# A change to a kernel

A Trainium2 kernel in Tile for eight cores. Each change is traced through the code before it is run; then its result is given, and at the end why.

## The inputs

From the reference program:

~~~python
D_MODEL = 1024
BATCH = 1
SEQ = 1024
DEPTH = 1
D_MIX = D_MODEL
D_POOL = D_MIX // 2
POOL_WINDOWS = (2, 4, 8, 16)
N_POOL_GROUPS = len(POOL_WINDOWS)
POOL_GROUP = D_POOL // N_POOL_GROUPS
HEAD_DIM = 64
D_ATTN = D_MIX - D_POOL
N_HEADS = D_ATTN // HEAD_DIM
N_KV_HEADS = 2
GQA_GROUP = N_HEADS // N_KV_HEADS
D_KV = N_KV_HEADS * HEAD_DIM
WINDOW = 128
BLOCK = 128
IN_WIDTHS = (D_POOL, D_POOL, D_ATTN, D_KV, D_KV, D_ATTN)
D_IN = sum(IN_WIDTHS)
EPS = 1e-6
NEG_INF = -1e30
kernel_name = "hybrid_pool_swa_sink_parallel_heads"
_drawn_inputs = setup_float32
def setup_float32(seed: int = 0) -> dict:
    key = jax.random.key(0)
    ks = jax.random.split(key, 9)
    x = jax.random.normal(ks[0], (BATCH, SEQ, D_MODEL), jnp.float32)
    w_in = jax.random.normal(ks[1], (DEPTH, D_MODEL, D_IN), jnp.float32) * D_MODEL ** -0.5
    pool_w = jax.random.normal(ks[2], (DEPTH, N_POOL_GROUPS, POOL_GROUP, POOL_GROUP), jnp.float32) * POOL_GROUP ** -0.5
    pool_scale = 1.0 + 0.1 * jax.random.normal(ks[3], (DEPTH, D_POOL), jnp.float32)
    attn_sinks = 0.5 * jax.random.normal(ks[4], (DEPTH, N_HEADS), jnp.float32)
    w_out = jax.random.normal(ks[5], (DEPTH, D_MIX, D_MODEL), jnp.float32) * D_MIX ** -0.5
    norm_pre = 1.0 + 0.1 * jax.random.normal(ks[6], (DEPTH, D_MODEL), jnp.float32)
    norm_post = 1.0 + 0.1 * jax.random.normal(ks[7], (DEPTH, D_MODEL), jnp.float32)
    return {"x": x, "w_in": w_in, "pool_w": pool_w, "pool_scale": pool_scale,
            "attn_sinks": attn_sinks, "w_out": w_out, "norm_pre": norm_pre, "norm_post": norm_post}
def setup_float32(seed=0):
    import zlib
    import numpy as np
    out = dict(_drawn_inputs(seed))
    spreads = {}
    factors = {'attn_sinks': 5.971}
    for name, (base, spread) in spreads.items():
        noise = np.random.default_rng([zlib.crc32(name.encode()), seed]).standard_normal(out[name].shape)
        drawn = base * np.exp(spread * noise) if base else spread * noise
        out[name] = __import__('jax').numpy.asarray(drawn.astype(out[name].dtype))
    for name, factor in factors.items():
        out[name] = (out[name] * factor).astype(out[name].dtype)
    return out
def setup_inputs():
    return {k: jnp.asarray(v).astype(jnp.bfloat16) for k, v in setup_float32(0).items()}
~~~

## The kernel

This version passes the check below. Lines that stand in the diff are not repeated here, as marked.

~~~python
import numpy as np
import ml_dtypes
import concourse.bass as bass
from concourse import mybir
from concourse.replica_groups import get_cc_xor_peer_info
BF = mybir.dt.bfloat16
F32 = mybir.dt.float32
# ... lines 8 to 55 stand in the diff
    wo = ins["w_out"][0].rearrange("(k p) c -> p k c", p=P)
    pw = ins["pool_w"][0].rearrange("g c d -> c g d")
    with (
        nc.allow_non_contiguous_dma(reason="small vectors"),
        tc.tile_pool(name="w", bufs=1) as wp,
        tc.tile_pool(name="ps", bufs=1, space=PSUM) as pp,
# ... lines 62 to 294 stand in the diff
                r = arm.logical % 8
# ... lines 296 to 302 stand in the diff
                        nc.sync.dma_start(out=out[0, q * P : (q + 1) * P, :], in_=gat[:, q, :])
                else:
                    peer = get_cc_xor_peer_info(arm.logical, r, node_id_4=arm.node_id_4)
                    cc.remote_dma(
                        gat[:, r, :], o_sb[:], remote_sem=cc.sems[r - 1],
                        pid=peer.peer_pid, routing_id=peer.peer_routing_id, dma_engine_mask=peer.peer_dma_mask,
                    )
~~~

## The check

Each version is built for the chip and then run in the instruction-level simulator with its race detector on. The run must end, and the outputs must be finite and agree with the reference within bounds. A version can fail by a data race, a semaphore race, a deadlock, NaN or inf, wrong values, a read of memory that it has not written, or a refusal by the build. The simulator fills memory that was never written with NaN and refuses most reads of bytes that still belong to an earlier tile. Tile gives a tile its slot at its first write; tiles of one tag take their slots in the order in which the code first writes them, while other ready work may be reordered; a deadlock over slots is found when the kernel is built.

## Change 1, to the kernel above

~~~diff
--- before.py
+++ after.py
@@ -8,48 +8,46 @@
 AF = mybir.ActivationFunctionType
 ALU = mybir.AluOpType
 PSUM = bass.MemoryType.PSUM
-POOL, SP = mybir.EngineType.Pool, mybir.EngineType.SP
+PE, ACT, DVE, POOL, SP = (
+    mybir.EngineType.PE,
+    mybir.EngineType.Activation,
+    mybir.EngineType.DVE,
+    mybir.EngineType.Pool,
+    mybir.EngineType.SP,
+)
 P = 128
 D = 1024
 KT = 8
 WINDOWS = (2, 4, 8, 16)
 EPS = 1e-6
 NEG = -1e30
-C_PC = 256
-NTAB = 256 + 4 * P
+NF = 4 + 8 + 1 + 64
 def input_shard_spec():
     return {}
 def _tables():
     i = np.arange(P)
-    tab = np.zeros((8, P, NTAB), np.float32)
-    pp = np.zeros((8, 32, 4 * P), np.float32)
-    f32 = np.zeros((P, 12), np.float32)
-    for r in range(8):
-        dist = i[:, None] + P - np.arange(2 * P)[None, :]
-        ok = (dist >= 0) & (dist < P)
-        if r == 0:
-            ok = ok & (np.arange(2 * P) >= P)[None, :]
-        tab[r, :, 0:256] = np.where(ok, -dist, NEG)
-        for j, w in enumerate(WINDOWS):
-            cnt = np.minimum(i + 1, w) if r == 0 else np.full(P, w)
-            band = ((i[:, None] <= i[None, :]) & (i[:, None] > i[None, :] - w)) / cnt[None, :]
-            tab[r, :, C_PC + j * P : C_PC + (j + 1) * P] = band - np.eye(P)
-            if r > 0:
-                prev = (i[:, None] - P > i[None, :] - w) / float(w)
-                pp[r, :, j * P : (j + 1) * P] = prev[96:128]
+    dist = i[:, None] + P - np.arange(2 * P)[None, :]
+    ok = (dist >= 0) & (dist < P)
+    ok0 = ok & (np.arange(2 * P) >= P)[None, :]
+    dm = np.stack([np.where(ok0 if r == 0 else ok, -dist, NEG) for r in range(8)])
+    f32 = np.zeros((8, P, NF), np.float32)
     for hd in range(8):
         slope = 2.0 ** -(hd + 1)
-        f32[:, 4 + hd] = slope
-        f32[64 * (hd % 2) : 64 * (hd % 2) + 64, hd // 2] = 0.125 / slope
-    return tab.astype(ml_dtypes.bfloat16), pp.astype(ml_dtypes.bfloat16), f32
+        f32[:, :, 4 + hd] = slope
+        f32[:, 64 * (hd % 2) : 64 * (hd % 2) + 64, hd // 2] = 0.125 / slope
+    f32[1:, :, 12] = 1.0
+    for j, w in enumerate(WINDOWS):
+        for r in range(8):
+            cnt = np.minimum(np.arange(16) + 1, w) if r == 0 else np.full(16, w)
+            f32[r, :, 13 + j * 16 : 13 + (j + 1) * 16] = (w / cnt)[None, :]
+    return dm.astype(ml_dtypes.bfloat16), f32
 def kernel(tc, ins, outs):
     nc = tc.nc
     x = ins["x"]
     out = outs[0]
-    tab_np, pp_np, f32_np = _tables()
+    dm_np, f32_np = _tables()
     t_id = nc.inline_tensor(np.eye(P, dtype=np.float32).astype(ml_dtypes.bfloat16), name="tab_id")
-    t_tab = nc.inline_tensor(tab_np, name="tab_tab")
-    t_pp = nc.inline_tensor(pp_np, name="tab_pp")
+    t_dm = nc.inline_tensor(dm_np, name="tab_dm")
     t_f32 = nc.inline_tensor(f32_np, name="tab_f32")
     xr = x[0]
     wi = ins["w_in"][0].rearrange("(k p) c -> p k c", p=P)
@@ -62,233 +60,344 @@
     ):
         def sb(shape, dt, name, **kw):
             return wp.tile(shape, dt, name=name, **kw)
+        def acc(shape, dt=F32):
+            return pp.tile(shape, dt, name="acc", bufs=4)
+        def tps(shape):
+            return pp.tile(shape, BF, name="tp", bufs=2)
+        def sc(shape):
+            return pp.tile(shape, F32, name="sc", bufs=2)
         ident = sb([P, P], BF, "ident")
-        vec = sb([12, P], BF, "vec")
-        gporow = sb([1, D], BF, "gporow")
+        rows = sb([1, 2 * D], BF, "rows")
+        psr = sb([4, P], BF, "psr")
         snk = sb([P, 8], BF, "snk")
-        f32 = sb([P, 12], F32, "f32")
-        nc.scalar.dma_start(out=ident[:], in_=t_id[:, :])
-        nc.scalar.dma_start(out=vec[0:8, :], in_=ins["norm_pre"][0].rearrange("(k p) -> k p", p=P))
-        nc.scalar.dma_start(out=vec[8:12, :], in_=ins["pool_scale"][0].rearrange("(k p) -> k p", p=P))
-        nc.gpsimd.dma_start(out=gporow[:], in_=ins["norm_post"][:, :])
-        nc.gpsimd.dma_start(out=snk[:], in_=ins["attn_sinks"][:, :].to_broadcast([P, 8]))
-        nc.gpsimd.dma_start(out=f32[:], in_=t_f32[:, :])
-        epsb = sb([P, 1], F32, "epsb")
-        scr = sb([P, 1], F32, "scr")
-        ones = sb([1, P], BF, "ones")
-        nc.vector.memset(epsb[:], EPS)
-        nc.vector.memset(ones[:], 1.0)
-        nc.scalar.activation(out=scr[:], in_=epsb[:], func=AF.Sqrt)
-        pid = nc.sync.partition_id()
         x2 = [sb([P, D], BF, f"x2_{b}") for b in range(2)]
-        nc.sync.dma_start(out=x2[1][:], in_=xr[bass.ds(pid * P, P), :])
-        nc.sync.dma_start(out=x2[0][:], in_=xr[bass.ds((pid + 7) % 8 * P, P), :])
+        ft = sb([P, NF], F32, "ft")
+        dm = sb([P, 256], BF, "dm")
         wkv = sb([P, KT, 256], BF, "wkv")
-        nc.sync.dma_start(out=wkv[:], in_=wi[:, :, 1536:1792])
         wq = [sb([P, KT, 256], BF, f"wq{i}") for i in range(2)]
-        for i in range(2):
-            nc.sync.dma_start(out=wq[i][:], in_=wi[:, :, 1024 + i * 256 : 1280 + i * 256])
-        tab = sb([P, NTAB], BF, "tab")
-        nc.sync.dma_start(out=tab[:], in_=t_tab[bass.ds(pid, 1), :, :].rearrange("o p c -> (o p) c"))
-        wu = [sb([P, 4, 512], BF, f"wu{i}") for i in range(2)]
-        for i in range(2):
-            nc.sync.dma_start(out=wu[i][:], in_=wi[:, 4 * i : 4 * i + 4, 0:512])
+        wu = [sb([P, KT, 256], BF, f"wu{i}") for i in range(2)]
+        wpg = [sb([P, KT, 256], BF, f"wpg{i}") for i in range(2)]
         wag = [sb([P, KT, 256], BF, f"wag{i}") for i in range(2)]
-        for i in range(2):
-            nc.sync.dma_start(out=wag[i][:], in_=wi[:, :, 1792 + i * 256 : 2048 + i * 256])
-        ppt = sb([P, 4 * P], BF, "ppt")
-        nc.sync.dma_start(out=ppt[96:128, :], in_=t_pp[bass.ds(pid, 1), :, :].rearrange("o p c -> (o p) c"))
         wgr = sb([P, 4, P], BF, "wgr")
-        nc.sync.dma_start(out=wgr[:], in_=pw)
-        wpg = [sb([P, KT, 256], BF, f"wpg{i}") for i in range(2)]
-        for i in range(2):
-            nc.sync.dma_start(out=wpg[i][:], in_=wi[:, :, 512 + i * 256 : 768 + i * 256])
         wos = [[sb([P, 4, 512], BF, f"wos{n}{kh}") for kh in range(2)] for n in range(2)]
-        for n in range(2):
-            for kh in range(2):
-                nc.sync.dma_start(out=wos[n][kh][:], in_=wo[:, kh * 4 : kh * 4 + 4, n * 512 : (n + 1) * 512])
-        vt = pp.tile([P, 12], BF, name="tp", bufs=2)
-        nc.tensor.transpose(out=vt[:], in_=vec[:], identity=ident[0:12, 0:12])
-        vcol = sb([P, 12], F32, "vcol")
-        nc.vector.tensor_copy(out=vcol[:], in_=vt[:])
-        gpo = sb([P, D], BF, "gpo")
-        for n in range(2):
-            gp_ = pp.tile([P, 512], F32, name="acc", bufs=4)
-            nc.tensor.matmul(gp_[:], lhsT=ones[:], rhs=gporow[:, n * 512 : (n + 1) * 512], start=True, stop=True)
-            nc.scalar.copy(out=gpo[:, n * 512 : (n + 1) * 512], in_=gp_[:])
-        nsk = sb([P, 8], F32, "nsk")
-        nc.vector.tensor_scalar(out=nsk[:], in0=snk[:], scalar1=-1.0, scalar2=None, op0=ALU.mult)
-        ss = sb([P, 2], F32, "ss")
-        sd = sb([P, 2], F32, "sd")
-        rstd = sb([P, 2], F32, "rstd")
-        junk = [sb([P, D], BF, f"junk{i}") for i in range(2)]
-        h2 = [sb([P, D], BF, f"h2_{b}") for b in range(2)]
-        nc.scalar.activation(out=junk[0][:], in_=x2[1][:], func=AF.Square, accum_out=ss[:, 1:2])
-        nc.vector.tensor_tensor_reduce(
-            out=junk[1][:], in0=x2[0][:], in1=x2[0][:], scale=1.0, scalar=0.0, op0=ALU.mult, op1=ALU.add,
-            accum_out=ss[:, 0:1],
-        )
-        nc.scalar.activation(out=sd[:], in_=ss[:], func=AF.Sqrt, scale=1.0 / D, bias=epsb[:])
-        nc.scalar.activation(out=scr[:], in_=sd[:, 0:1], func=AF.Tanh)
-        nc.vector.reciprocal(out=rstd[:], in_=sd[:])
-        hT = sb([P, KT, 256], BF, "hT")
-        for b in range(2):
-            nc.vector.tensor_scalar(out=h2[b][:], in0=x2[b][:], scalar1=rstd[:, b : b + 1], scalar2=None, op0=ALU.mult)
-        for k in range(KT):
-            tp = pp.tile([P, 256], BF, name="tp", bufs=2)
-            for b in range(2):
-                nc.tensor.transpose(out=tp[:, b * P : (b + 1) * P], in_=h2[b][:, k * P : (k + 1) * P], identity=ident[:])
-            if k % 2 == 0:
-                nc.vector.tensor_scalar(out=hT[:, k, :], in0=tp[:], scalar1=vcol[:, k : k + 1], scalar2=None, op0=ALU.mult)
-            else:
-                nc.scalar.activation(out=hT[:, k, :], in_=tp[:], func=AF.Copy, scale=vcol[:, k : k + 1])
-        kp = pp.tile([P, 256], F32, name="acc", bufs=4)
-        for k in range(KT):
-            nc.tensor.matmul(kp[:], lhsT=wkv[:, k, 0:P], rhs=hT[:, k, :], start=k == 0, stop=k == KT - 1)
-        kd = [sb([P, 256], BF, f"kd{i}") for i in range(2)]
-        nc.vector.tensor_copy(out=kd[0][0:64, :], in_=kp[0:64, :])
-        nc.scalar.copy(out=kd[0][64:128, :], in_=kp[0:64, :])
-        nc.vector.tensor_copy(out=kd[1][0:64, :], in_=kp[64:128, :])
-        nc.scalar.copy(out=kd[1][64:128, :], in_=kp[64:128, :])
-        vp = pp.tile([P, 2, P], F32, name="acc", bufs=4)
-        for b in range(2):
+        with tc.manual_schedule(engines={PE, ACT, DVE, POOL, SP}):
+            nc.scalar.dma_start(out=rows[:, 0:D], in_=ins["norm_pre"][:, :])
+            nc.scalar.dma_start(out=ident[:], in_=t_id[:, :])
+            nc.scalar.dma_start(out=rows[:, D : 2 * D], in_=ins["norm_post"][:, :])
+            nc.gpsimd.dma_start(out=psr[:], in_=ins["pool_scale"][0].rearrange("(k p) -> k p", p=P))
+            nc.gpsimd.dma_start(out=snk[:], in_=ins["attn_sinks"][:, :].to_broadcast([P, 8]))
+            pid = nc.sync.partition_id()
+            nc.sync.dma_start(out=x2[1][:], in_=xr[bass.ds(pid * P, P), :])
+            nc.sync.dma_start(out=x2[0][:], in_=xr[bass.ds((pid + 7) % 8 * P, P), :])
+            nc.sync.dma_start(out=ft[:], in_=t_f32[bass.ds(pid, 1), :, :].rearrange("o p c -> (o p) c"))
+            nc.sync.dma_start(out=wkv[:], in_=wi[:, :, 1536:1792])
+            nc.sync.dma_start(out=wq[0][:], in_=wi[:, :, 1024:1280])
+            nc.sync.dma_start(out=dm[:], in_=t_dm[bass.ds(pid, 1), :, :].rearrange("o p c -> (o p) c"))
+            nc.sync.dma_start(out=wq[1][:], in_=wi[:, :, 1280:1536])
+            for i in range(2):
+                nc.sync.dma_start(out=wu[i][:], in_=wi[:, :, i * 256 : i * 256 + 256])
+            for i in range(2):
+                nc.sync.dma_start(out=wpg[i][:], in_=wi[:, :, 512 + i * 256 : 768 + i * 256])
+            nc.sync.dma_start(out=wgr[:], in_=pw)
+            for i in range(2):
+                nc.sync.dma_start(out=wag[i][:], in_=wi[:, :, 1792 + i * 256 : 2048 + i * 256])
+            for n in range(2):
+                for kh in range(2):
+                    nc.sync.dma_start(out=wos[n][kh][:], in_=wo[:, kh * 4 : kh * 4 + 4, n * 512 : (n + 1) * 512])
+            epsb = sb([P, 1], F32, "epsb")
+            scr = sb([P, 1], F32, "scr")
+            ones = sb([1, P], BF, "ones")
+            wz = sb([P, 512], BF, "wz")
+            nc.vector.memset(wz[:], 0.0)
+            nc.vector.memset(epsb[:], EPS)
+            nc.vector.memset(ones[:], 1.0)
+            nc.scalar.activation(out=scr[:], in_=epsb[:], func=AF.Sqrt)
+            def warm(n):
+                for _ in range(n):
+                    wt = sc([P, 512])
+                    nc.tensor.matmul(wt[:], lhsT=wz[:, 0:P], rhs=wz[:], start=True, stop=True)
+            warm(5)
+            gpre = sb([P, D], BF, "gpre")
+            gpo = sb([P, D], BF, "gpo")
+            for n in range(2):
+                gp_ = acc([P, 512])
+                nc.tensor.matmul(gp_[:], lhsT=ones[:], rhs=rows[:, n * 512 : (n + 1) * 512], start=True, stop=True)
+                nc.vector.tensor_copy(out=gpre[:, n * 512 : (n + 1) * 512], in_=gp_[:])
+            gpp = []
+            for n in range(2):
+                gp_ = acc([P, 512])
+                nc.tensor.matmul(gp_[:], lhsT=ones[:], rhs=rows[:, D + n * 512 : D + (n + 1) * 512], start=True, stop=True)
+                gpp.append(gp_)
+            warm(6)
+            ss = sb([P, 2], F32, "ss")
+            sd = sb([P, 2], F32, "sd")
+            rstd = sb([P, 2], F32, "rstd")
+            rz = sb([P, 1], F32, "rz")
+            junk = [sb([P, D], BF, f"junk{i}") for i in range(2)]
+            xg = [sb([P, D], BF, f"xg{b}") for b in range(2)]
+            h2 = [sb([P, D], BF, f"h2_{b}") for b in range(2)]
+            hT = sb([P, KT, 256], BF, "hT")
+            for b in (1, 0):
+                nc.scalar.activation(out=junk[b][:], in_=x2[b][:], func=AF.Square, accum_out=ss[:, b : b + 1])
+                nc.scalar.activation(out=sd[:, b : b + 1], in_=ss[:, b : b + 1], func=AF.Sqrt, scale=1.0 / D, bias=epsb[:])
+                nc.vector.tensor_tensor(out=xg[b][:], in0=x2[b][:], in1=gpre[:], op=ALU.mult)
+            nc.scalar.activation(out=scr[:], in_=sd[:, 0:1], func=AF.Tanh)
+            for b in (1, 0):
+                nc.vector.reciprocal(out=rstd[:, b : b + 1], in_=sd[:, b : b + 1])
+                s_ = rstd[:, 1:2]
+                if b == 0:
+                    nc.vector.tensor_tensor(out=rz[:], in0=rstd[:, 0:1], in1=ft[:, 12:13], op=ALU.mult)
+                    s_ = rz[:]
+                tp = [tps([P, 4, P]) for _ in range(2)]
+                for n in range(2):
+                    sl = slice(n * 512, n * 512 + 512)
+                    nc.vector.tensor_scalar(out=h2[b][:, sl], in0=xg[b][:, sl], scalar1=s_, scalar2=None, op0=ALU.mult)
+                    for k in range(4):
+                        nc.tensor.transpose(
+                            out=tp[n][:, k, :], in_=h2[b][:, n * 512 + k * P : n * 512 + (k + 1) * P], identity=ident[:]
+                        )
+                nc.vector.tensor_copy(out=hT[:, 0:4, b * P : (b + 1) * P], in_=tp[0][:])
+                if b == 1:
+                    nc.vector.tensor_copy(out=hT[:, 4:8, b * P : (b + 1) * P], in_=tp[1][:])
+                else:
+                    nc.scalar.copy(out=hT[:, 4:8, b * P : (b + 1) * P], in_=tp[1][:])
+            nsk = sb([P, 8], F32, "nsk")
+            nc.vector.tensor_scalar(out=nsk[:], in0=snk[:], scalar1=-1.0, scalar2=None, op0=ALU.mult)
+            kde = [[sb([P, 256], BF, f"kd{g}{e}") for e in range(2)] for g in range(2)]
+            qT = [sb([P, P], BF, f"qT{t}") for t in range(4)]
+            s_sb = sb([P, 8, 256], F32, "s_sb")
+            prob = [sb([P, 256], BF, f"prob{i}") for i in range(8)]
+            mx = sb([P, 8], F32, "mx")
+            nm = sb([P, 8], F32, "nm")
+            se = sb([P, 8], F32, "se")
+            sx = sb([P, 8], F32, "sx")
+            rs = sb([P, 8], F32, "rs")
+            rinv = sb([P, 8], F32, "rinv")
+            kp = acc([P, 256])
             for k in range(KT):
-                nc.tensor.matmul(
-                    vp[:, b, :], lhsT=hT[:, k, b * P : (b + 1) * P], rhs=wkv[:, k, P:256], start=k == 0, stop=k == KT - 1
-                )
-        vh = sb([P, 2, P], BF, "vh")
-        nc.scalar.activation(out=vh[:], in_=vp[:], func=AF.Copy, scale=0.5)
-        qT = sb([P, 4, P], BF, "qT")
-        s_sb = sb([P, 8, 256], F32, "s_sb")
-        prob = sb([P, 8, 256], BF, "prob")
-        mx = sb([P, 8], F32, "mx")
-        nm = sb([P, 8], F32, "nm")
-        se = sb([P, 8], F32, "se")
-        sx = sb([P, 8], F32, "sx")
-        rs = sb([P, 8], F32, "rs")
-        rinv = sb([P, 8], F32, "rinv")
-        for g in range(2):
-            gs = slice(4 * g, 4 * g + 4)
-            for t in (2 * g, 2 * g + 1):
-                qp = pp.tile([P, P], F32, name="acc", bufs=4)
+                nc.tensor.matmul(kp[:], lhsT=wkv[:, k, 0:P], rhs=hT[:, k, :], start=k == 0, stop=k == KT - 1)
+            nc.vector.tensor_copy(out=kde[0][0][0:64, :], in_=kp[0:64, :])
+            nc.scalar.copy(out=kde[0][1][64:128, :], in_=kp[0:64, :])
+            def q_tile(t):
+                qp = acc([P, P])
                 for k in range(KT):
                     nc.tensor.matmul(
-                        qp[:], lhsT=wq[g][:, k, (t % 2) * P : (t % 2 + 1) * P], rhs=hT[:, k, P:256],
+                        qp[:], lhsT=wq[t // 2][:, k, (t % 2) * P : (t % 2 + 1) * P], rhs=hT[:, k, P:256],
                         start=k == 0, stop=k == KT - 1,
                     )
                 if t % 2 == 0:
-                    nc.vector.tensor_scalar(out=qT[:, t, :], in0=qp[:], scalar1=f32[:, t : t + 1], scalar2=None, op0=ALU.mult)
+                    nc.vector.tensor_scalar(out=qT[t][:], in0=qp[:], scalar1=ft[:, t : t + 1], scalar2=None, op0=ALU.mult)
                 else:
-                    nc.scalar.activation(out=qT[:, t, :], in_=qp[:], func=AF.Copy, scale=f32[:, t : t + 1])
-            for t in (2 * g, 2 * g + 1):
-                sp = pp.tile([P, 2, 256], F32, name="sc", bufs=2)
+                    nc.scalar.activation(out=qT[t][:], in_=qp[:], func=AF.Copy, scale=ft[:, t : t + 1])
+            def score(t):
+                sp = sc([P, 2, 256])
                 for e in range(2):
                     hd = 2 * t + e
                     eh = slice(64 * e, 64 * e + 64)
-                    nc.tensor.matmul(sp[:, e, :], lhsT=qT[eh, t, :], rhs=kd[g][eh, :], start=True, stop=True)
+                    nc.tensor.matmul(sp[:, e, :], lhsT=qT[t][eh, :], rhs=kde[t // 2][e][eh, :], start=True, stop=True)
+                for e in range(2):
+                    hd = 2 * t + e
                     nc.vector.tensor_tensor_reduce(
-                        out=s_sb[:, hd, :], in0=sp[:, e, :], in1=tab[:, 0:256], scale=f32[:, 4 + hd : 5 + hd],
+                        out=s_sb[:, hd, :], in0=sp[:, e, :], in1=dm[:], scale=ft[:, 4 + hd : 5 + hd],
                         scalar=-3.0e38, op0=ALU.add, op1=ALU.max, accum_out=mx[:, hd : hd + 1],
                     )
-            nc.vector.scalar_tensor_tensor(
-                out=nm[:, gs], in0=mx[:, gs], scalar=-1.0, in1=nsk[:, gs], op0=ALU.mult, op1=ALU.min
-            )
-            nc.vector.tensor_tensor(out=se[:, gs], in0=nm[:, gs], in1=nsk[:, gs], op=ALU.subtract)
-            for hd in range(4 * g, 4 * g + 4):
-                nc.scalar.activation(
-                    out=prob[:, hd, :], in_=s_sb[:, hd, :], func=AF.Exp, bias=nm[:, hd : hd + 1],
-                    accum_out=rs[:, hd : hd + 1],
-                )
-            nc.scalar.activation(out=sx[:, gs], in_=se[:, gs], func=AF.Exp)
-            nc.vector.tensor_tensor(out=rs[:, gs], in0=rs[:, gs], in1=sx[:, gs], op=ALU.add)
-            nc.vector.reciprocal(out=rinv[:, gs], in_=rs[:, gs])
-        ub = [sb([P, 512], BF, f"u{b}") for b in range(2)]
-        ups = [pp.tile([P, 512], F32, name="acc", bufs=4) for _ in range(2)]
-        for i in range(2):
+            def softmax_a(t):
+                ts_ = slice(2 * t, 2 * t + 2)
+                nc.vector.scalar_tensor_tensor(
+                    out=nm[:, ts_], in0=mx[:, ts_], scalar=-1.0, in1=nsk[:, ts_], op0=ALU.mult, op1=ALU.min
+                )
+                for hd in range(2 * t, 2 * t + 2):
+                    nc.scalar.activation(
+                        out=prob[hd][:], in_=s_sb[:, hd, :], func=AF.Exp, bias=nm[:, hd : hd + 1],
+                        accum_out=rs[:, hd : hd + 1],
+                    )
+            def softmax_b(g):
+                gs = slice(4 * g, 4 * g + 4)
+                nc.vector.tensor_tensor(out=se[:, gs], in0=nm[:, gs], in1=nsk[:, gs], op=ALU.subtract)
+                nc.scalar.activation(out=sx[:, gs], in_=se[:, gs], func=AF.Exp)
+            def softmax_c(g):
+                gs = slice(4 * g, 4 * g + 4)
+                nc.vector.tensor_tensor(out=rs[:, gs], in0=rs[:, gs], in1=sx[:, gs], op=ALU.add)
+                nc.vector.reciprocal(out=rinv[:, gs], in_=rs[:, gs])
+            q_tile(0)
+            q_tile(1)
+            nc.vector.tensor_copy(out=kde[1][0][0:64, :], in_=kp[64:128, :])
+            nc.scalar.copy(out=kde[1][1][64:128, :], in_=kp[64:128, :])
+            score(0)
+            score(1)
+            vp = acc([P, 2, P])
             for b in range(2):
-                for k in range(4 * i, 4 * i + 4):
-                    nc.tensor.matmul(
-                        ups[b][:], lhsT=hT[:, k, b * P : (b + 1) * P], rhs=wu[i][:, k % 4, :],
-                        start=k == 0, stop=k == KT - 1,
-                    )
-        nc.scalar.copy(out=ub[0][96:128, :], in_=ups[0][96:128, :])
-        nc.vector.tensor_copy(out=ub[1][:], in_=ups[1][:])
-        an = sb([P, 8, 64], BF, "an")
-        for g in range(2):
-            pt = pp.tile([P, 4, 2, P], BF, name="tp", bufs=2)
-            pT = sb([P, 4, 2, P], BF, "pT", bufs=2)
-            for j in range(4):
-                for c in range(2):
-                    nc.tensor.transpose(out=pt[:, j, c, :], in_=prob[:, 4 * g + j, c * P : (c + 1) * P], identity=ident[:])
-            nc.vector.tensor_copy(out=pT[:, 0:2], in_=pt[:, 0:2])
-            nc.scalar.copy(out=pT[:, 2:4], in_=pt[:, 2:4])
-            op = pp.tile([P, 4, 64], F32, name="sc", bufs=2)
-            for j in range(4):
-                for c in range(2):
-                    nc.tensor.matmul(
-                        op[:, j, :], lhsT=pT[:, j, c, :], rhs=vh[:, c, g * 64 : g * 64 + 64], start=c == 0, stop=c == 1
-                    )
-            nc.vector.tensor_tensor(
-                out=an[:, 4 * g : 4 * g + 4, :], in0=op[:],
-                in1=rinv[:, 4 * g : 4 * g + 4].unsqueeze(2).to_broadcast([P, 4, 64]), op=ALU.mult,
-            )
-        plp = pp.tile([P, 4, P], F32, name="acc", bufs=4)
-        for j in range(4):
-            js = slice(j * P, (j + 1) * P)
-            nc.tensor.matmul(plp[:, j, :], lhsT=ub[1][:, js], rhs=tab[:, C_PC + j * P : C_PC + (j + 1) * P], start=True, stop=False)
-            nc.tensor.matmul(plp[:, j, :], lhsT=ub[0][96:128, js], rhs=ppt[96:128, js], start=False, stop=True, tile_position=(96, 0))
-        pld = sb([P, 4, P], BF, "pld")
-        nc.scalar.activation(out=pld[:], in_=plp[:], func=AF.Copy, scale=0.5)
-        def gate(w, nm_):
-            sg = sb([P, 4, P], BF, "sg_" + nm_)
-            th = sb([P, 4, P], F32, "th_" + nm_)
-            gp = pp.tile([P, 4, P], F32, name="acc", bufs=4)
-            for t in range(4):
                 for k in range(KT):
                     nc.tensor.matmul(
-                        gp[:, t, :], lhsT=w[t // 2][:, k, (t % 2) * P : (t % 2 + 1) * P], rhs=hT[:, k, P:256],
+                        vp[:, b, :], lhsT=hT[:, k, b * P : (b + 1) * P], rhs=wkv[:, k, P:256],
                         start=k == 0, stop=k == KT - 1,
                     )
-            nc.scalar.activation(out=th[:], in_=gp[:], func=AF.Tanh, scale=0.5)
-            nc.vector.scalar_tensor_tensor(out=sg[:], in0=th[:], scalar=1.0, in1=gp[:], op0=ALU.add, op1=ALU.mult)
-            return sg
-        mixa = sb([P, 4, P], BF, "mixa")
-        mixp = sb([P, 4, P], BF, "mixp")
-        sg_a = gate(wag, "a")
-        at = pp.tile([P, 4, P], BF, name="tp", bufs=2)
-        for t in range(4):
-            nc.tensor.transpose(out=at[:, t, :], in_=an[:].rearrange("p h d -> p (h d)")[:, t * P : (t + 1) * P], identity=ident[:])
-        nc.vector.tensor_tensor(out=mixa[:], in0=at[:], in1=sg_a[:], op=ALU.mult)
-        mp = pp.tile([P, 4, P], F32, name="acc", bufs=4)
-        for j in range(4):
-            nc.tensor.matmul(mp[:, j, :], lhsT=wgr[:, j, :], rhs=pld[:, j, :], start=True, stop=True)
-        mps = sb([P, 4, P], F32, "mps")
-        for j in range(4):
-            nc.vector.tensor_scalar(out=mps[:, j, :], in0=mp[:, j, :], scalar1=vcol[:, 8 + j : 9 + j], scalar2=None, op0=ALU.mult)
-        sg_p = gate(wpg, "p")
-        nc.scalar.activation(out=scr[:], in_=epsb[:], func=AF.Sqrt)
-        nc.vector.tensor_tensor(out=mixp[:], in0=mps[:], in1=sg_p[:], op=ALU.mult)
-        yps = [pp.tile([P, 512], F32, name="acc", bufs=4) for _ in range(2)]
-        s2 = sb([P, 2], F32, "s2")
-        yg = [sb([P, 512], F32, f"yg{n}") for n in range(2)]
-        for n in range(2):
-            for k in range(KT):
-                lhsT = mixp[:, k, :] if k < 4 else mixa[:, k - 4, :]
-                nc.tensor.matmul(yps[n][:], lhsT=lhsT, rhs=wos[n][k // 4][:, k % 4, :], start=k == 0, stop=k == KT - 1)
-            nc.scalar.activation(out=junk[n][:, 0:512], in_=yps[n][:], func=AF.Square, accum_out=s2[:, n : n + 1])
-            nc.vector.tensor_tensor(out=yg[n][:], in0=yps[n][:], in1=gpo[:, n * 512 : (n + 1) * 512], op=ALU.mult)
-        m2 = sb([P, 1], F32, "m2")
-        d2 = sb([P, 1], F32, "d2")
-        r2 = sb([P, 1], F32, "r2")
-        nc.vector.tensor_tensor(out=m2[:], in0=s2[:, 0:1], in1=s2[:, 1:2], op=ALU.add)
-        nc.scalar.activation(out=d2[:], in_=m2[:], func=AF.Sqrt, scale=1.0 / D, bias=epsb[:])
-        nc.vector.reciprocal(out=r2[:], in_=d2[:])
-        o_sb = sb([P, D], BF, "o_sb")
-        for n in range(2):
-            sl = slice(n * 512, (n + 1) * 512)
-            nc.vector.scalar_tensor_tensor(
-                out=o_sb[:, sl], in0=yg[n][:], scalar=r2[:], in1=x2[1][:, sl], op0=ALU.mult, op1=ALU.add
+            vh = sb([P, 2, P], BF, "vh")
+            nc.scalar.activation(out=vh[:], in_=vp[:], func=AF.Copy, scale=0.5)
+            softmax_a(0)
+            q_tile(2)
+            q_tile(3)
+            softmax_a(1)
+            softmax_b(0)
+            score(2)
+            score(3)
+            us = sb([P, 4, 144], F32, "us")
+            for i in range(2):
+                up = acc([P, 2, 144])
+                for j in range(2):
+                    for k in range(KT):
+                        nc.tensor.matmul(
+                            up[:, j, :], lhsT=wu[i][:, k, j * P : (j + 1) * P], rhs=hT[:, k, 112:256],
+                            start=k == 0, stop=k == KT - 1,
+                        )
+                nc.scalar.copy(out=us[:, 2 * i : 2 * i + 2, :], in_=up[:])
+            softmax_a(2)
+            softmax_c(0)
+            softmax_a(3)
+            softmax_b(1)
+            l1 = sb([P, 4, 143], F32, "l1")
+            l2 = sb([P, 4, 141], F32, "l2")
+            l3 = sb([P, 137], F32, "l3")
+            sw = sb([P, 4, P], F32, "sw")
+            pld = sb([P, 4, P], BF, "pld")
+            def gadd(out_, a_, b_):
+                nc.gpsimd.tensor_tensor(out=out_, in0=a_, in1=b_, op=ALU.add)
+            gadd(sw[:, 0, :], us[:, 0, 16:144], us[:, 0, 15:143])
+            gadd(l1[:, 1:4, :], us[:, 1:4, 1:144], us[:, 1:4, 0:143])
+            gadd(sw[:, 1, :], l1[:, 1, 15:143], l1[:, 1, 13:141])
+            gadd(l2[:, 2:4, :], l1[:, 2:4, 2:143], l1[:, 2:4, 0:141])
+            gadd(sw[:, 2, :], l2[:, 2, 13:141], l2[:, 2, 9:137])
+            gadd(l3[:], l2[:, 3, 4:141], l2[:, 3, 0:137])
+            gadd(sw[:, 3, :], l3[:, 9:137], l3[:, 1:129])
+            nc.gpsimd.tensor_tensor(
+                out=sw[:, :, 0:16], in0=sw[:, :, 0:16], in1=ft[:, 13:77].rearrange("p (j i) -> p j i", j=4), op=ALU.mult
             )
+            an = sb([P, 8, 64], BF, "an")
+            def pv(g):
+                pT = []
+                for a in range(2):
+                    pt = tps([P, 2, 2, P])
+                    t_ = sb([P, 2, 2, P], BF, f"pT{a}", bufs=2)
+                    for j in range(2):
+                        for c in range(2):
+                            nc.tensor.transpose(
+                                out=pt[:, j, c, :], in_=prob[4 * g + 2 * a + j][:, c * P : (c + 1) * P], identity=ident[:]
+                            )
+                    if a == 0:
+                        nc.vector.tensor_copy(out=t_[:], in_=pt[:])
+                    else:
+                        nc.scalar.copy(out=t_[:], in_=pt[:])
+                    pT.append(t_)
+                return pT
+            def pv2(g, pT):
+                op = sc([P, 4, 64])
+                for j in range(4):
+                    for c in range(2):
+                        nc.tensor.matmul(
+                            op[:, j, :], lhsT=pT[j // 2][:, j % 2, c, :], rhs=vh[:, c, g * 64 : g * 64 + 64],
+                            start=c == 0, stop=c == 1,
+                        )
+                nc.vector.tensor_tensor(
+                    out=an[:, 4 * g : 4 * g + 4, :], in0=op[:],
+                    in1=rinv[:, 4 * g : 4 * g + 4].unsqueeze(2).to_broadcast([P, 4, 64]), op=ALU.mult,
+                )
+            def gate_mm(gp, w, ts_):
+                for t in ts_:
+                    for k in range(KT):
+                        nc.tensor.matmul(
+                            gp[:, t, :], lhsT=w[t // 2][:, k, (t % 2) * P : (t % 2 + 1) * P], rhs=hT[:, k, P:256],
+                            start=k == 0, stop=k == KT - 1,
+                        )
+            def gate_act(gp, nm_):
+                sg = sb([P, 4, P], BF, "sg_" + nm_)
+                th = sb([P, 4, P], F32, "th_" + nm_)
+                nc.scalar.activation(out=th[:], in_=gp[:], func=AF.Tanh, scale=0.5)
+                nc.vector.scalar_tensor_tensor(out=sg[:], in0=th[:], scalar=1.0, in1=gp[:], op0=ALU.add, op1=ALU.mult)
+                return sg, th
+            mixa = sb([P, 4, P], BF, "mixa")
+            mixp = sb([P, 4, P], BF, "mixp")
+            gpm = acc([P, 4, P])
+            gate_mm(gpm, wpg, (0, 1))
+            pT0 = pv(0)
+            gate_mm(gpm, wpg, (2, 3))
+            pv2(0, pT0)
+            sg_p, _ = gate_act(gpm, "p")
+            for n in range(2):
+                nc.scalar.copy(out=gpo[:, n * 512 : (n + 1) * 512], in_=gpp[n][:])
+            softmax_c(1)
+            pT1 = pv(1)
+            for j, w in enumerate(WINDOWS):
+                nc.vector.scalar_tensor_tensor(
+                    out=pld[:, j, :], in0=sw[:, j, :], scalar=1.0 / w, in1=us[:, j, 16:144], op0=ALU.mult, op1=ALU.subtract
+                )
+            vt = tps([P, 4])
+            nc.tensor.transpose(out=vt[:], in_=psr[:], identity=ident[0:4, 0:4])
+            psc = sb([P, 4], F32, "psc")
+            nc.vector.tensor_scalar(out=psc[:], in0=vt[:], scalar1=0.5, scalar2=None, op0=ALU.mult)
+            gam = acc([P, 4, P])
+            gate_mm(gam, wag, (0, 1))
+            pv2(1, pT1)
+            mp = acc([P, 4, P])
+            for j in range(4):
+                nc.tensor.matmul(mp[:, j, :], lhsT=wgr[:, j, :], rhs=pld[:, j, :], start=True, stop=True)
+            for j in range(4):
+                nc.vector.scalar_tensor_tensor(
+                    out=mixp[:, j, :], in0=mp[:, j, :], scalar=psc[:, j : j + 1], in1=sg_p[:, j, :],
+                    op0=ALU.mult, op1=ALU.mult,
+                )
+            gate_mm(gam, wag, (2, 3))
+            at = tps([P, 4, P])
+            for t in range(4):
+                nc.tensor.transpose(
+                    out=at[:, t, :], in_=an[:].rearrange("p h d -> p (h d)")[:, t * P : (t + 1) * P], identity=ident[:]
+                )
+            sg_a, th_a = gate_act(gam, "a")
+            nc.scalar.activation(out=scr[:], in_=th_a[:, 0, 0:1], func=AF.Sqrt, scale=0.0, bias=epsb[:])
+            nc.vector.tensor_tensor(out=mixa[:], in0=at[:], in1=sg_a[:], op=ALU.mult)
+            segs = [(0, 512), (512, 256), (768, 256)]
+            yps = [acc([P, 512]), acc([P, 256]), acc([P, 256])]
+            s2 = sb([P, 3], F32, "s2")
+            yg = [sb([P, w], F32, f"yg{i}") for i, (o, w) in enumerate(segs)]
+            def ymm(i, kh):
+                o, w = segs[i]
+                n = o // 512
+                for k in range(4 * kh, 4 * kh + 4):
+                    lhsT = mixp[:, k, :] if k < 4 else mixa[:, k - 4, :]
+                    nc.tensor.matmul(
+                        yps[i][:], lhsT=lhsT, rhs=wos[n][kh][:, k % 4, o - 512 * n : o - 512 * n + w],
+                        start=k == 0, stop=k == KT - 1,
+                    )
+            def ysq(i):
+                o, w = segs[i]
+                nc.scalar.activation(out=junk[0][:, o : o + w], in_=yps[i][:], func=AF.Square, accum_out=s2[:, i : i + 1])
+            def ygm(i):
+                o, w = segs[i]
+                nc.vector.tensor_tensor(out=yg[i][:], in0=yps[i][:], in1=gpo[:, o : o + w], op=ALU.mult)
+            m2 = sb([P, 1], F32, "m2")
+            m3 = sb([P, 1], F32, "m3")
+            d2 = sb([P, 1], F32, "d2")
+            r2 = sb([P, 1], F32, "r2")
+            ymm(0, 0)
+            ymm(0, 1)
+            ysq(0)
+            ygm(0)
+            ymm(1, 0)
+            ymm(2, 0)
+            ymm(1, 1)
+            ysq(1)
+            ymm(2, 1)
+            ysq(2)
+            nc.vector.tensor_tensor(out=m2[:], in0=s2[:, 0:1], in1=s2[:, 1:2], op=ALU.add)
+            ygm(1)
+            nc.vector.tensor_tensor(out=m3[:], in0=m2[:], in1=s2[:, 2:3], op=ALU.add)
+            nc.scalar.activation(out=d2[:], in_=m3[:], func=AF.Sqrt, scale=1.0 / D, bias=epsb[:])
+            ygm(2)
+            nc.vector.reciprocal(out=r2[:], in_=d2[:])
+            o_sb = sb([P, D], BF, "o_sb")
+            for i, (o, w) in enumerate(segs):
+                nc.vector.scalar_tensor_tensor(
+                    out=o_sb[:, o : o + w], in0=yg[i][:], scalar=r2[:], in1=x2[1][:, o : o + w], op0=ALU.mult, op1=ALU.add
+                )
         gat = sb([P, 8, D], BF, "gat")
         with tc.collective(replica_groups=[list(range(8))], shared_outs=[gat[:]], sems=7, stream="g") as cc:
             for arm in tc.SwitchCoreId([POOL, SP], n=256):
@@ -296,7 +405,7 @@
                 if r == 0:
                     cc.wait_entry_barrier(synchronizes=[gat[:]])
                     nc.sync.dma_start(out=out[0, 0:P, :], in_=o_sb[:])
-                    for q in range(1, 8):
+                    for q in (1, 2, 4, 5, 6, 3, 7):
                         src = get_cc_xor_peer_info(arm.logical ^ q, q, node_id_4=arm.node_id_4)
                         cnt = bin(src.peer_dma_mask).count("1")
                         cc.wait_inc(cc.sems[q - 1], cnt, acquire=[gat[:, q, :]])
~~~

### Trace

1. The diff, in order.
 - Engine names; `_tables` now gives `dm` [8,P,256] and `f32` [8,P,77] (`NF = 77`). The band matrices are gone.
 - PSUM helpers: `acc` 4 slots, `tp` 2, `sc` 2, eight banks in all.
 - Loads: `rows`, `psr`, `ft`, `dm`, and the `w_in` weights in 256-column pieces, under `tc.manual_schedule`.
 - `warm` matmuls into `sc`; `gpre` and `gpp` broadcasts into `acc`.
 - Norm: `xg`, `rz`, `h2`, `hT`.
 - `kde[g][e]`, `qT[t]`, `prob[i]`; `score` issues two matmuls, then two reductions.
 - Pooling becomes GpSimd adds on `us`, `l1`, `l2`, `l3`, `sw`.
 - `pv`/`pv2`, the gates, and the output projection in three segments.
 - The receive order becomes `(1, 2, 4, 5, 6, 3, 7)`.

2. Tables. Is column 13+16j+i used consistently? 4+8+1+64 = 77, and `ft[:, 13:77]` viewed as (j i) gives [P,4,16], the shape of `sw[:, :, 0:16]`. On core 0, column 12 is 0, so `rz` is 0 and the previous block becomes zero; its V and U rows vanish. Masked K scores still get NEG from `dm`. Closed.

3. Norm. Each `ss`, `sd` and `rstd` column is written before it is read, with b=1 first. `gpre` is written by the two copies before `xg`. The old code scaled by norm_pre after the transpose; now `xg` is rounded to bf16 first, one more rounding of ordinary size. `tp[n][:, k, :]` fills [P,4,P] bf16, 1024 bytes, inside one bank. `hT[:, 0:4, ...]` and `hT[:, 4:8, ...]` cover all eight k.

4. Do `acc` slots deadlock with in-order engines? `gpre` takes A and B and the DVE copies free them. `gpp` takes C and D until the late `nc.scalar.copy(out=gpo...)`. `kp` takes A and qp0 takes B. qp1 needs B, freed by `qT[0]` on DVE; that instruction precedes the `kde[1]` copies and waits only on PE work already issued. Both `kde[1]` copies precede `vp`, which can then take a freed slot. `vh` is on ACT before qp2 and qp3 need slots. The two `up` tiles follow `qT[2]` and `qT[3]`. `gpm` follows an `up` evacuation.

 At the end, `gpo` frees C and D before `gam` and `mp`; the three `yps` need three slots, and mixp's reads free `mp` while `sg_a` frees `gam`. Every releasing instruction stands earlier than the claim that needs it. No cycle.

5. `tp` and `sc`. b=0's tiles wait for b=1's two DVE copies, already issued. `pv(0)`, `pv(1)`, `vt` and `at` each follow the copy or multiply that frees an older tile. `warm` tiles have no reader, so only PE's write holds them. score(2) reuses sp0 after its reductions. The SBUF `pT{a}` tiles have two slots and two uses each.

6. Pooling indices. `us` column 16 is local token 0. l1[i] sums us i and i+1. sw1 for token 0 is l1[15]+l1[13], that is us 13..16: four. l2[13]+l2[9] gives us 9..16: eight. l3[9]+l3[1] gives us 1..16: sixteen. The last token uses l3[136] and l3[128], with l3 of length 137. Unwritten `l1[:, 0]` and `l2[:, 0:2]` are never read. GpSimd touches only SBUF. The 0.5 that left `pld` reappears in `psc`, matching the gate's factor of two.

7. `score`. The producers match: e=0 reads `kde[..][0][0:64]` and e=1 reads `kde[..][1][64:128]`, exactly the written halves. The PE lines are now `nc.tensor.matmul(sp[:, e, :], lhsT=qT[t][eh, :], rhs=kde[t // 2][e][eh, :], start=True, stop=True)` for e=0 and then e=1, with nothing else between them.

 `sp` is [P,2,256] fp32, 2048 bytes, so one bank. e=0 writes bytes 0..1023 and e=1 bytes 1024..2047 on all four quadrants. The second `start=True` clears bits, not data, so the values alone survive.

8. Are the two writes ordered? Their operands start at partitions 0 and 64 with K=64, so they sit in different row tiles. The Trainium skill's PSUM page states that different row tiles may not access one bank at the same time, that software must synchronize them, and that such writes of one tiling mode into one bank and quadrant raise PSUM_COLLISION from four columns up. Here there are 256. The TensorE page says matmuls in distinct row groups run concurrently, starting about 4 ns apart. Completion in program order does not separate overlapping write streams.

9. Does Tile add a wait? It gives two TensorE instructions of one bank queue order only, which does not suffice across row tiles; separate PSUM tiles are the stated condition for safety. In the old code `tensor_tensor_reduce` of e=0 stood between the matmuls. PE e=1 then had to wait for that DVE read, because same-bank pairs of two engines are serialized, and the DVE read waited for PE e=0. The split loop, with its now unused `hd = 2 * t + e`, removes that chain. Nothing printed replaces it, for any t.

10. Could another instruction separate them? `manual_schedule` lists PE, and no PE instruction stands between e=0 and e=1 of one call. The operands of e=1 (`qT[t]`, `kde[t // 2][1]`) may arrive later for t=0, since the e=1 half comes from ACT. For t=1, `kde[0]` is complete and both halves of `qT[1]` come from one ACT instruction, so neither matmul has anything of its own left to wait for. The hazard stands there.

11. The remaining places. The old `plp` mixed a K=128 matmul with a 32-row tile; it is removed. `op`, `vp`, `up` and the gates use K=128 on the full array and close each group before the next opens. `mixp`, `mixa` and `sg` each take one PSUM tensor. `softmax_c(0)` follows exps 0..3 and `sx`; `softmax_c(1)` precedes `pv2(1)`. The `yps` segments index `wos` at 0, 0 and 256 correctly, and `s2` has three columns.

12. The receive order. Each q waits on its own `cc.sems[q - 1]` and acquires `gat[:, q, :]`; the reordering changes neither counts nor senders. Closed.

13. Weighing. Values, slots and indices close. The one fault is in `score`: two row tiles write one PSUM bank with no wait between them, certain in program order from t=1 on. What stays open is whether the detector flags a PE–PE pair; the check counts bank conflicts as races. The forecast is a PSUM bank conflict in the score matmuls.

Verdict before the run: it fails with a data race (chance of passing: 37 in 100).

### Result

The version failed with a data race.

~~~text
concourse.bass_interp.WorkerRaceCondition: Worker process crashed during simulation: 1 (exit code 1), 2 (exit code 1), 3 (exit code 1), 4 (exit code 1), 5 (exit code 1), 6 (exit code 1), 7 (exit code 1), 8 (exit code 1)
Worker 1 raised bass_rust.PsumBankConflict: PSUM bank conflict (core 0): PE WRITE(sc_298) and the earlier PE WRITE(sc_298) both use PSUM bank 1, partitions 0-31, and nothing orders them: the earlier instruction is PE instruction #112 and engine PE is only synchronized with PE instructions through #94. PSUM collision: two Tensor Engine matmuls from different row tiles (stationary operands at SBUF partitions 0 and 64, tiling mode 64x128) write the same PSUM bank quadrant (partitions 0-127 and 0-127) without ordering. The PE array runs different row tiles of one tiling mode concurrently; on trn2  [cut]
Prior Instruction I-299 :  PE Matmult out=[dt.float32@sc_298_set:[[512, 128], [1, 256]]] in=[dt.bfloat16@kd00_242_set:[[256, 64], [1, 256]], dt.bfloat16@qT0_246_set:[[128, 64], [1, 128]]] start_tensor_calc=True stop_tensor_calc=True tile_size=(64, 128) tile_position=(0, 0) ldweights=False  update:S[PE_88]++1 layer=timed_kernel
Current Instruction I-300 :  PE Matmult wait:S[Activation_88]>=8 out=[dt.float32@sc_298_set+256:[[512, 128], [1, 256]]] in=[dt.bfloat16@kd01_243_set+16384:[[256, 64], [1, 256]], dt.bfloat16@qT0_246_set+8192:[[128, 64], [1, 128]]] start_tensor_calc=True stop_tensor_calc=True tile_size=(64, 128) tile_position=(64, 0) ldweights=False  update:S[PE_88]++1 layer=timed_kernel
Prior Instruction Traceback:
File "kernel.py", line 226, in kernel
score(0)
File "kernel.py", line 197, in score
nc.tensor.matmul(sp[:, e, :], lhsT=qT[t][eh, :], rhs=kde[t // 2][e][eh, :], start=True, stop=True)
~~~

## Trying a fix

Steps 7 to 10 found this fault: PE instruction #112 (`I-299`) and `I-300` write both halves of `sc_298`, PSUM bank 1, from partitions 0 and 64. It shows already in `score(0)`, since the Activation wait reaches PE only through #94. A repair gives each row tile its own bank.

~~~diff
--- before.py
+++ after.py
@@ -191,13 +191,13 @@
                     nc.scalar.activation(out=qT[t][:], in_=qp[:], func=AF.Copy, scale=ft[:, t : t + 1])
             def score(t):
-                sp = sc([P, 2, 256])
+                sp = [sc([P, 256]) for _ in range(2)]
                 for e in range(2):
                     hd = 2 * t + e
                     eh = slice(64 * e, 64 * e + 64)
-                    nc.tensor.matmul(sp[:, e, :], lhsT=qT[t][eh, :], rhs=kde[t // 2][e][eh, :], start=True, stop=True)
+                    nc.tensor.matmul(sp[e][:], lhsT=qT[t][eh, :], rhs=kde[t // 2][e][eh, :], start=True, stop=True)
                 for e in range(2):
                     hd = 2 * t + e
                     nc.vector.tensor_tensor_reduce(
-                        out=s_sb[:, hd, :], in0=sp[:, e, :], in1=dm[:], scale=ft[:, 4 + hd : 5 + hd],
+                        out=s_sb[:, hd, :], in0=sp[e][:], in1=dm[:], scale=ft[:, 4 + hd : 5 + hd],
                         scalar=-3.0e38, op0=ALU.add, op1=ALU.max, accum_out=mx[:, hd : hd + 1],
                     )
~~~

The pair now fills both `sc` slots, two different banks, and the total stays at eight. Each later `sc` claim waits for the reduction that read the slot, and that reduction waited for its matmul, so reuse is ordered. Every reduction stands before the next claim, so no cycle over slots arises. The remaining risk is a fault after `score(0)` that the crash hid, such as in the pooling or the output segments; none was found in the trace. Chance of passing: 88 in 100.

The patched version passed the check.

The run confirms that separate `sc` tiles satisfy the check and that the check finds no later fault; the patched version was not run on a chip. The try credits the Activation wait with reaching PE #94, which the message does not say. With each matmul or transpose counted as a weight load and a matmul, `I-299` is #112 and the last matmul of `q_tile(0)` is #94, which PE knows through the DVE write of `qT[0]`; the Activation wait, for the copy out of `kp`, reaches only #78. The patch cures the fault and keeps the two matmuls of a pair unordered between themselves. It gives up the spare slot: each matmul of the next `score` call now waits for the reduction that read its bank in the call before. The unused `hd` line stays.

## Why change 1 failed

The deciding rule is in the Trainium skill's PSUM page: two TensorE writes from different row tiles of one tiling mode may not meet in one bank and quadrant without an order between them, and queue order does not count. Before the change, the `tensor_tensor_reduce` between the matmuls gave that order. A chip would be harmed: the page measured error 1004 for such writes at four or more fp32 columns per matmul.

The trace in hindsight. The forecast was right. Steps 7 to 9 decided it.

Step 10 stops short: it shows the hazard for t=1 and leaves t=0 open, and step 13 then calls it "certain in program order from t=1 on", which is too narrow. The report is already at `score(0)`. The wait on ACT there covers `kde[0][1]`, an operand, and does not order the second write after the first.

The result settles step 13's doubt "whether the detector flags a PE–PE pair": it does. Step 3 is wrong to count "one more rounding": the old path rounded to bf16 at `h2` and at the scaled `hT`, the new one rounds at `xg` and at `h2` and then only copies, so there are two in each; the verdict did not rest on it.

To carry over. When two matmuls from different row tiles of one tiling mode (here with operands at partitions 0 and 64) have nothing that orders them, for instance because a change moved a reader out from between them, check whether both write one quadrant of one PSUM bank, and do not count a wait for an operand as an order between the two writes unless the instruction that wrote the operand had itself waited for the first matmul.
